# A change to a kernel

A Trainium2 kernel in raw Bass. Each change is traced through the code before it is run; then its result is given, and at the end why.

## The inputs

From the reference program:

~~~python
D_MODEL = 1024
BATCH = 1
SEQ = 1024
DEPTH = 2
N_MIXERS = 2
ROPE_THETA = 500000.0
NORM_EPS = 1e-6
Q_BLOCK = 128
MLA_HEADS = 16
MLA_Q_LORA = 384
MLA_KV_LORA = 256
MLA_NOPE = 64
MLA_ROPE = 32
MLA_V = 64
MLA_QK = MLA_NOPE + MLA_ROPE
MLA_DOWN = MLA_Q_LORA + MLA_KV_LORA + MLA_ROPE
DIFF_HEADS = 8
DIFF_HEAD_DIM = 64
DIFF_V = 2 * DIFF_HEAD_DIM
DIFF_ROPE = DIFF_HEAD_DIM // 4
DIFF_QK_WIDTH = DIFF_HEADS * 2 * DIFF_HEAD_DIM
DIFF_V_WIDTH = DIFF_HEADS * DIFF_V
DIFF_QKV = 2 * DIFF_QK_WIDTH + DIFF_V_WIDTH
D_FF = 2816
CONV_WIDTH = 3
N_MLA_LAYERS = (DEPTH + N_MIXERS - 1) // N_MIXERS
N_DIFF_LAYERS = DEPTH // N_MIXERS
kernel_name = 'hybrid_mla_diffattn_convffn_encoder'
_drawn_inputs = setup_inputs
def setup_inputs(seed: int = 0) -> dict:
    key = jax.random.key(seed)
    ks = jax.random.split(key, 24)
    f32 = jnp.float32
    def dense(k, lead, fan_in, fan_out):
        return jax.random.normal(k, lead + (fan_in, fan_out), f32) * fan_in ** -0.5
    def gain(k, shape):
        return 1.0 + 0.02 * jax.random.normal(k, shape, f32)
    na, nb = (N_MLA_LAYERS,), (N_DIFF_LAYERS,)
    return {
        'x': jax.random.normal(ks[0], (BATCH, SEQ, D_MODEL), f32),
        'positions': jnp.broadcast_to(jnp.arange(SEQ, dtype=jnp.int32), (BATCH, SEQ)),
        'attn_norm_g': gain(ks[1], (DEPTH, D_MODEL)),
        'ffn_norm_g': gain(ks[2], (DEPTH, D_MODEL)),
        'final_norm_g': gain(ks[3], (D_MODEL,)),
        'mla_w_down': dense(ks[4], na, D_MODEL, MLA_DOWN),
        'mla_q_norm_g': gain(ks[5], na + (MLA_Q_LORA,)),
        'mla_kv_norm_g': gain(ks[6], na + (MLA_KV_LORA,)),
        'mla_w_uq': dense(ks[7], na, MLA_Q_LORA, MLA_HEADS * MLA_QK),
        'mla_w_ukv': dense(ks[8], na, MLA_KV_LORA, MLA_HEADS * (MLA_NOPE + MLA_V)),
        'mla_w_o': dense(ks[9], na, MLA_HEADS * MLA_V, D_MODEL),
        'diff_w_qkv': dense(ks[10], nb, D_MODEL, DIFF_QKV),
        'diff_lam_q1': 0.1 * jax.random.normal(ks[11], nb + (DIFF_HEAD_DIM,), f32),
        'diff_lam_k1': 0.1 * jax.random.normal(ks[12], nb + (DIFF_HEAD_DIM,), f32),
        'diff_lam_q2': 0.1 * jax.random.normal(ks[13], nb + (DIFF_HEAD_DIM,), f32),
        'diff_lam_k2': 0.1 * jax.random.normal(ks[14], nb + (DIFF_HEAD_DIM,), f32),
        'diff_w_o': dense(ks[15], nb, DIFF_V_WIDTH, D_MODEL),
        'ffn_w_up': dense(ks[16], (DEPTH,), D_MODEL, 2 * D_FF),
        'ffn_conv_w': jax.random.normal(ks[17], (DEPTH, CONV_WIDTH, 2 * D_FF), f32) * CONV_WIDTH ** -0.5,
        'ffn_conv_b': 0.02 * jax.random.normal(ks[18], (DEPTH, 2 * D_FF), f32),
        'ffn_w_down': dense(ks[19], (DEPTH,), D_FF, D_MODEL),
    }
def setup_inputs(seed=0):
    import zlib
    import numpy as np
    out = dict(_drawn_inputs(seed))
    spreads = {}
    factors = {'final_norm_g': 26.928,
     'mla_q_norm_g': 8.0,
     'mla_kv_norm_g': 8.0,
     'diff_lam_k2': 146.992,
     'ffn_norm_g': 8.0,
     'diff_lam_q1': 14.074,
     'diff_lam_k1': 38.126,
     'diff_lam_q2': 25.392,
     'ffn_conv_b': 8.0,
     'diff_w_qkv': 3.197,
     'diff_w_o': 3.214}
    for name, (base, spread) in spreads.items():
        noise = np.random.default_rng([zlib.crc32(name.encode()), seed]).standard_normal(out[name].shape)
        drawn = base * np.exp(spread * noise) if base else spread * noise
        out[name] = __import__('jax').numpy.asarray(drawn.astype(out[name].dtype))
    for name, factor in factors.items():
        out[name] = (out[name] * factor).astype(out[name].dtype)
    return out
~~~

## The kernel

This version passes the check below. Parts that the changes do not touch are left out, as marked.

~~~python
import math
from contextlib import ExitStack
import numpy as np
import concourse.bass as bass
from concourse import mybir
F32 = mybir.dt.float32
F32R = mybir.dt.float32r
I32 = mybir.dt.int32
ACT = mybir.ActivationFunctionType
ALU = mybir.AluOpType
AX_X = mybir.AxisListType.X
P = 128
D_MODEL = 1024
SEQ = 1024
HALF = 512
KT = D_MODEL // P
QT = SEQ // P
NORM_EPS = 1e-6
# ... lines 19 to 25 left out
DIFF_HEADS, DIFF_DIM = 8, 64
DIFF_V = 2 * DIFF_DIM
DIFF_ROPE = DIFF_DIM // 4
# ... lines 29 to 32 left out
FT = D_FF // P
GROUPS = FT // 2
# ... lines 35 to 38 left out
V_CONV_B = V_CONV_W + 2 * 3 * 2 * FT
# ... lines 40 to 51 left out
C_IDENT, C_PAIR, C_ROPE = 0, P, 2 * P
# ... lines 53 to 62 left out
def need(eng, sem, count):
    if isinstance(count, int) and count <= 0:
        return
    eng.wait_ge(sem, count)
def flat(ap):
    return ap.rearrange("p a n -> p (a n)")
def by_half(buf, first=0):
    return lambda k, half: buf[:, first + k, half * HALF:(half + 1) * HALF]
class Norm:
    def __init__(self, sem, tag, n, width, stat, per_tile=False):
        self.n, self.width, self.stat, self.per_tile = n, width, stat, per_tile
        self.steps = [(k, h) for k in range(n) for h in range(2)] if per_tile else \
# ... lines 75 to 81 left out
    def sum_in(self, x, sq, acc, psum_sum, x_ready=None):
        self.x, self.sq, self.acc, self.psum_sum, self.x_ready = x, sq, acc, psum_sum, x_ready
    def scale_in(self, x, gain, hi, lo, scaled, psum_rstd, x_ready=None):
        self.x, self.gain, self.hi, self.lo = x, gain, hi, lo
        self.scaled, self.psum_rstd, self.x_ready = scaled, psum_rstd, x_ready
# ... lines 87 to 107 left out
def norm_act(act, nm, between=None):
    for i, (k, half) in enumerate(nm.steps):
        if between and i == nm.n:
            between()
        norm_high(act, nm, k, half)
# ... lines 113 to 116 left out
def norm_add(dve, nm, k):
    dve.wait_ge(nm.sq_ready, k + 1)
    if k == 0:
        ins = dve.tensor_copy(nm.acc, nm.sq[0])
    else:
        dve.wait_ge(nm.sq_added, k)
        ins = dve.tensor_tensor(nm.acc, nm.acc, nm.sq[k % len(nm.sq)], ALU.add)
    ins.then_inc(nm.sq_added, 1)
# ... lines 125 to 132 left out
    cols = slice(half * HALF, (half + 1) * HALF)
# ... lines 134 to 136 left out
    last = k - len(nm.scaled)
# ... lines 138 to 140 left out
    rstd = nm.psum_rstd[k % len(nm.psum_rstd)]
# ... lines 142 to 145 left out
    for k, half in nm.steps:
# ... lines 147 to 152 left out
def norm_pool(pool, nm, between=None):
    for i, (k, half) in enumerate(nm.steps):
        if between and i == nm.n:
            between()
        if k % 2 == 0:
            norm_low(pool, nm, k, half, nm.lo_even)
def norm_sum(pe, nm, ones, added=None):
    pe.wait_ge(nm.sq_added, nm.n if added is None else added)
    for t in range(QT):
        mm = pe.matmul(nm.psum_sum[:, t:t + 1], nm.acc[:, t * P:(t + 1) * P], ones[:, 0:1],
                       start=(t == 0), stop=(t == QT - 1), skip_group_check=True)
    mm.then_inc(nm.sq_summed, 1)
def norm_sum_last(pe, nm, ones, added):
    last = nm.sq[(nm.n - 1) % len(nm.sq)]
    for first, (squares, ready, count) in enumerate(((nm.acc, nm.sq_added, added), (last, nm.sq_ready, nm.n))):
# ... lines 168 to 183 left out
def norm_wait(pe, nm, k, half):
    pe.wait_ge(nm.hi_ready, nm.step_no(k, half) + 1)
    pe.wait_ge(nm.lo_odd if k % 2 else nm.lo_even, nm.lo_count(k, half))
def norm_done(eng, nm):
    eng.wait_ge(nm.scaled_ready, 2 * nm.n)
class WeightSlot:
    def __init__(self, sem, tag, space, used=None, count=lambda n: n, total=0):
        self.raw, self.hi, self.lo = space
        self.total = total
        self.loaded, self.hi_done, self.lo_done = sem(tag + "_loaded"), sem(tag + "_hi_done"), sem(tag + "_lo_done")
        self.used, self.count = used or sem(tag + "_used"), count
def weight_space(sb, tag, tiles=KT):
    return [sb(tag + part, [P, tiles, P], dt) for part, dt in (("_raw", F32), ("_hi", F32R), ("_lo", F32R))]
class Ahead:
    def __init__(self, slots, sources):
        self.slots, self.sources = slots, sources
    def load(self, sp, old):
        for w, last, source in zip(self.slots, old, self.sources):
            if last:
                sp.wait_ge(last.hi_done, last.total)
                sp.wait_ge(last.lo_done, last.total)
# ... lines 205 to 213 stand in the diff
    eng.dma_start(w.raw[:], source).then_inc(w.loaded, 16)
def split_high(act, w, n, used=None):
    act.wait_ge(w.loaded, 16 * (n + 1))
    if not (isinstance(n, int) and n == 0):
        act.wait_ge(w.used, w.count(n) if used is None else used)
    act.activation(w.hi[:], w.raw[:], ACT.Copy).then_inc(w.hi_done, 1)
def split_low(pool, w, n):
    pool.wait_ge(w.hi_done, n + 1)
    pool.tensor_tensor(w.lo[:], w.raw[:], w.hi[:].bitcast(F32), ALU.subtract).then_inc(w.lo_done, 1)
def wait_weight(pe, w, n):
    pe.wait_ge(w.hi_done, n + 1)
    pe.wait_ge(w.lo_done, n + 1)
def three_passes(pe, out, w_hi, w_lo, x_hi, x_lo, start, stop):
    pe.matmul(out, w_hi, x_hi, start=start, stop=False)
    pe.matmul(out, w_hi, x_lo, start=False, stop=False)
    return pe.matmul(out, w_lo, x_hi, start=False, stop=stop)
# ... lines 230 to 242 left out
    freq, turn, phase = [cst[:, C_ROPE + i:C_ROPE + i + 1] for i in range(3)]
# ... lines 244 to 266 left out
    for rows, table in ((slice(0, 32), diff_tables[0]), (slice(32, 64), diff_tables[1])):
        for q in (0, 64):
            act.activation(table[q:q + 32, :], r.ang[rows, :], ACT.Sin, scale=sign[rows, :]).then_inc(r.table_done, 1)
def project_phase(nc, tag, x, hh, hl, w_dram, cst, ones, attn_dram, outputs, x_dram, spill_dram, nm, out_norm, slots,
                  ahead):
    with ExitStack() as c:
        def sb(name, shape, dt):
            return c.enter_context(nc.sbuf_tensor(tag + name, shape, dt))
        def sem(name):
            return nc.alloc_semaphore(name=tag + name)
        o_raw = sb("o_raw", [P, KT, SEQ], F32) if outputs is None else outputs
        x_loaded, x_spilled = sem("x_loaded"), sem("x_spilled")
        o_loaded = [sem(f"o_loaded{k}") for k in range(KT)] if outputs is None else None
        o_hi, o_lo = sem("o_hi"), sem("o_lo")
        out_added = sem("out_added")
        warm = sb("warm", [P, 1], F32)
        acc = [c.enter_context(nc.psum_tensor(f"{tag}acc{s}", [P, SEQ], F32)) for s in range(2)]
        sq = [sb(f"sq{i}", [P, SEQ], F32) for i in range(2)]
        sq_acc = sb("sq_acc", [P, SEQ], F32)
        total = c.enter_context(nc.psum_tensor(tag + "total", [P, HALF], F32))
        out_norm.sum_in(lambda k: flat(x[:, bass.ds(k, 1), :]), [q[:] for q in sq], sq_acc[:], total[:, 0:QT])
        normed = nm is not None
        if normed:
            scaled = [nc.alloc_sbuf_tensor_at(f"{tag}scaled{i}", [P, SEQ], F32, offset=RAW_AT + 4 * SEQ * i)
                      for i in range(3)]
# ... lines 292 to 298 stand in the diff
            if outputs is None:
                for k in range(KT):
                    sp.dma_start(o_raw[:, k, :], attn_dram[k]).then_inc(o_loaded[k], 16)
            sp.dma_start(x[:], x_dram).then_inc(x_loaded, 16)
            def spill(m):
                sp.wait_ge(out_added, m + 1)
                sp.dma_start(spill_dram[:, bass.ds(m, 1), :], x[:, bass.ds(m, 1), :]).then_inc(x_spilled, 16)
# ... lines 306 to 311 left out
                spill(KT - 2 + s)
            sp.wait_ge(x_spilled, 16 * KT)
# ... lines 314 to 344 stand in the diff
                    split_low(pool, slots[s], i)
            ahead.split_low(pool)
        @block.vector
        def _(dve):
# ... lines 349 to 358 left out
            def add(i, s):
                m = 2 * i + s
                dve.wait_ge(slots[s].used, i + 1)
                xm = flat(x[:, bass.ds(m, 1), :])
                dve.tensor_tensor(xm, xm, acc[s][:], ALU.add).then_inc(out_added, 1)
            for s in range(2):
                add(0, s)
            def add_square(m, s):
# ... lines 367 to 377 stand in the diff
        def _(pe):
# ... lines 379 to 407 stand in the diff
        self.hi_done, self.lo_done, self.total, self.used, self.count = hi_done, lo_done, total, used, count
B11, B22, B21, T2, T1, T3, T4 = range(7)
B12 = T4
# ... lines 411 to 429 left out
        def sem(name):
            return nc.alloc_semaphore(name=f"up{layer}_{name}")
# ... lines 432 to 437 left out
        first, second = slice(0, 4), slice(4, 8)
        self.hi, self.lo = [{"A11": spaces[0][i][:, first, :], "A12": spaces[0][i][:, second, :],
                             "S3": spaces[1][i][:, first, :], "A22": spaces[1][i][:, second, :],
                             "S1": local[:, 0], "S2": local[:, 1], "S4": local[:, 2]}
                            for i, local in ((1, local_hi), (2, local_lo))]
        self.raw_loaded = [sem(f"raw_loaded{i}") for i in range(2)]
        self.summed, self.hi_done, self.lo_done = sem("summed"), sem("block_hi"), sem("block_lo")
        self.plain = [WeightSlot(sem, "plain0", spaces[0]), WeightSlot(sem, "plain1", [spaces[1][0], *value])]
    def block_raw(self, par, name):
        first, second = slice(0, 4), slice(4, 8)
# ... lines 448 to 477 left out
    def split_high(self, act, old):
        split_high(act, self.blocks.plain[1], 0)
        act.wait_ge(self.blocks.summed, 3)
        for name in ("S4", "S2", "S1"):
            block_high(act, self.blocks, 1, 1, name)
        act.wait_ge(old[0].used, old[0].count(old[0].total))
        split_high(act, self.blocks.plain[0], 0)
    def split_low(self, pool):
        add_sums(pool, self.blocks, 1, 1, 32)
        split_low(pool, self.blocks.plain[1], 0)
        for name in ("S4", "S2", "S1"):
            block_low(pool, self.blocks, 1, 1, name)
        split_low(pool, self.blocks.plain[0], 0)
def ffn_phase(nc, layer, x, x_out, x_dram, y_dram, up_dram, down_dram, vecs, cst, ones, nm, out_norm, blocks, spaces, ahead):
    tag = f"ffn{layer}_"
    with ExitStack() as c:
        def at(name, shape, dt, offset):
            return nc.alloc_sbuf_tensor_at(tag + name, shape, dt, offset=offset)
        def sem(name):
            return nc.alloc_semaphore(name=tag + name)
# ... lines 498 to 567 left out
        def groups(eng, step):
            step(0, 0, 1)
            step(1, 1, 1)
            with eng.Fori(1, (GROUPS - 1) // 2) as i:
                step(2 * i, 0, i + 1)
                step(2 * i + 1, 1, i + 1)
            step(GROUPS - 1, 0, (GROUPS + 1) // 2)
# ... lines 575 to 640 left out
        def _(act):
# ... lines 642 to 645 left out
            def t_high(t):
                for q in range(2):
                    n = T_STEPS.index((t, q))
                    act.wait_ge(t_done, n + 1)
                    if t == T4:
                        act.wait_ge(prod, 4)
                    act.activation(t_part(b_hi, t, q), t_raw(t, q), ACT.Copy).then_inc(t_hi, 1)
            def centre(s, q, par):
                act.activation(conv[:, s, :], value if s else gate(par), ACT.Identity,
                               bias=vec(V_CONV_B + 2 * FT * layer, s, q),
# ... lines 656 to 663 left out
            def copy_first(par, p):
                act.wait_ge(prod, product_no(p, "P1"))
                need(act, u2_done, p - 1)
                act.activation(s1, bank(BANK_A[par]), ACT.Copy).then_inc(s1_done, 1)
# ... lines 668 to 672 left out
            def cycle(p, par, m):
                act.wait_ge(summed, 4 * p)
# ... lines 675 to 683 stand in the diff
                if not is_last(p):
                    act.wait_ge(raw_loaded[1 - par], 32 * m)
                    need(act, prod, free(p + 1, "A11"))
                    block_high(act, blocks, p + 1, 1 - par, "A11")
# ... lines 688 to 693 stand in the diff
                    act.wait_ge(c21_done, p - 1)
# ... lines 695 to 739 left out
        def _(pool):
            def t_low(t):
                for q in range(2):
                    pool.wait_ge(t_hi, T_STEPS.index((t, q)) + 1)
                    pool.tensor_tensor(t_part(b_lo, t, q), t_raw(t, q), t_part(b_hi, t, q).bitcast(F32),
                                       ALU.subtract).then_inc(t_lo_pool, 1)
# ... lines 746 to 748 left out
            t_low(T1)
            def cycle(p, par, m):
                pool.wait_ge(lo_done, block_no(p, "S2"))
# ... lines 752 to 764 stand in the diff
                        block_low(pool, blocks, p + 1, 1 - par, name)
# ... lines 766 to 776 left out
                                       ALU.subtract).then_inc(d_lo, 1)
# ... lines 778 to 783 stand in the diff
            dve.wait_ge(nm.scaled_ready, 2 * KT)
# ... lines 785 to 787 left out
            def t_low(t):
                for q in range(2):
                    dve.wait_ge(t_hi, T_STEPS.index((t, q)) + 1)
                    dve.tensor_tensor(t_part(b_lo, t, q), t_raw(t, q), t_part(b_hi, t, q).bitcast(F32),
                                      ALU.subtract).then_inc(t_lo_dve, 1)
# ... lines 793 to 822 left out
            def cycle(p, par, m):
# ... lines 824 to 831 left out
                dve.tensor_tensor(bank(BANK_C[par]), v, bank(BANK_C[par]), ALU.add).then_inc(c12_done, 1)
# ... lines 833 to 836 left out
            t_low(T3)
            convolve(1, 0, 0)
            convolve(0, 0, 0)
# ... lines 840 to 846 stand in the diff
                    for half in range(2):
                        n = 2 * m + half
# ... lines 849 to 857 stand in the diff
        def _(pe):
            def passes(out, hi, lo, x_hi, x_lo, start, stop):
                pe.matmul(out, hi, x_hi, start=start, stop=False, skip_group_check=True)
                pe.matmul(out, hi, x_lo, start=False, stop=False, skip_group_check=True)
# ... lines 862 to 950 left out
        def sb(name, shape, dt):
            return c.enter_context(nc.sbuf_tensor(tag + name, shape, dt))
        def sem(name):
            return nc.alloc_semaphore(name=tag + name)
# ... lines 955 to 960 left out
        stat = [sb(f"stat{i}", [P, QT], F32) for i in range(3)]
# ... lines 962 to 965 left out
        acc = [psum(f"acc{s}", SEQ) for s in range(2)]
        total, spare = psum("total", HALF), psum("spare", HALF)
        rstd = psum("rstd", SEQ)
        total_cols = total[:, 0:QT]
        nm = Norm(sem, "mn", KT, D_MODEL, stat[0])
# ... lines 971 to 1099 left out
def mla_attention_phase(nc, lat, table, w_dram, cst, outputs, w, proj_ready, ahead):
    tag = "mat_"
    LAG_T, LAG_V = 2, 5
    HT = QT
    Q_SLOTS, V_SLOT, KV_SLOTS, SPLIT_SLOT = (0, 2), 4, (5, 6), 6
    with ExitStack() as c:
        def sb(name, shape, dt):
            return c.enter_context(nc.sbuf_tensor(tag + name, shape, dt))
        def sem(name):
            return nc.alloc_semaphore(name=tag + name)
        def psum(name, cols):
            return c.enter_context(nc.psum_tensor(tag + name, [P, cols], F32))
        q_hi = [sb(f"q_hi{b}", [P, SEQ], F32R) for b in range(2)]
        q_lo = [sb(f"q_lo{b}", [P, SEQ], F32R) for b in range(2)]
        q32 = sb("q32", [P, HALF], F32)
        v32 = sb("v32", [P, SEQ], F32)
        passed = sb("passed", [P, 1], F32)
# ... lines 1117 to 1123 left out
        row_sum = sb("row_sum", [P, 2 * HT], F32)
        inv_sum = sb("inv_sum", [P, 2 * HT], F32)
# ... lines 1126 to 1128 left out
        scores_ready, max_ready, shift_ready, exp_done, inv_ready, probs_scaled = [
            sem(n) for n in ("scores_ready", "max_ready", "shift_ready", "exp_done", "inv_ready",
                             "probs_scaled")]
# ... lines 1132 to 1134 left out
        proj_taken, proj_act, q_hi_done, q_lo_done, v_zero, passed_on = [
            sem(n) for n in ("proj_taken", "proj_act", "q_hi_done", "q_lo_done", "v_zero",
                             "passed_on")]
# ... lines 1138 to 1394 left out
def latent_attention(nc, space, weight_spaces, x_dram, pos_dram, down_dram, head_dram, table_dram, vecs, cst,
                     ones, ahead):
    def sem(name):
        return nc.alloc_semaphore(name=name)
    slots = [WeightSlot(sem, f"mdn_w{i}", weight_spaces[i], total=MLA_UNITS // 2) for i in range(2)]
# ... lines 1400 to 1402 left out
    with ExitStack() as c:
        def sb(name, shape, dt):
            return c.enter_context(nc.sbuf_tensor(name, shape, dt))
        lat = Latent(sb)
        table = sb("lat_table", [P, SEQ], F32)
        with nc.sbuf_tensor("mdn_hh", [P, KT, SEQ], F32R) as hh, nc.sbuf_tensor("mdn_hl", [P, KT, SEQ], F32R) as hl:
# ... lines 1409 to 1411 left out
def diff_attention_phase(nc, x, hh, hl, w_dram, table_dram, lam_dram, x_dram, attn_dram, vecs, cst, ones, nm, o_norm, slots,
                         proj_ready, ahead):
    tag = "dif_"
    LAG_V = 5
    HT = QT
    with ExitStack() as c:
        def sb(name, shape, dt):
            return c.enter_context(nc.sbuf_tensor(tag + name, shape, dt))
        def sem(name):
            return nc.alloc_semaphore(name=tag + name)
        def psum(name, cols):
            return c.enter_context(nc.psum_tensor(tag + name, [P, cols], F32))
        pt = sb("pt", [P, 4, QT, 2 * P], F32R)
        pt_hi, pt_lo = [pt[:, i] for i in (0, 1)], [pt[:, i] for i in (2, 3)]
        wkv, wq = slots
        cosine, sine = sb("cosine", [P, SEQ], F32), sb("sine", [P, SEQ], F32)
# ... lines 1428 to 1450 stand in the diff
        (proj_taken, v_hi_done, shuffled, cos_done, sine_done, rotated_ready, rot_hi, q_lo_done, k_lo_done) = [
            sem(n) for n in ("proj_taken", "v_hi_done", "shuffled", "cos_done", "sine_done",
                             "rotated", "rot_hi", "q_lo_done", "k_lo_done")]
        sums_taken = sem("sums_taken")
# ... lines 1455 to 1461 left out
        o_sum = o_ps[:, 2 * P:2 * P + QT]
        K0, K1, Q0, V0, V1, Q1, TURN0, TURN1 = range(8)
# ... lines 1464 to 1471 left out
        ROT = {K0: 0, K1: 1, Q0: 2, Q1: 3}
        SWAP_HALVES = [i ^ (DIFF_ROPE // 2) for i in range(32)]
# ... lines 1474 to 1524 left out
        def _(act):
# ... lines 1526 to 1534 left out
            def take_turned_v(h, use):
                act.wait_ge(proj_ready, bank(h, use) + 1)
                need(act, o_ready, 4 * h)
                tiles = slice(4 * (use - TURN0), 4 * (use - TURN0) + 4)
                act.activation(v_hi[:, tiles, :], proj_ps[:].rearrange("p (k m) -> p k m", m=P),
                               ACT.Copy).then_inc(v_hi_done, 1)
            def high_parts(h, parity, use):
                act.wait_ge(rotated_ready, 4 * h + (ROT[use] + 1))
                cols = slice(HALF, SEQ) if use in SECOND else slice(0, HALF)
# ... lines 1544 to 1553 stand in the diff
                act.activation(o_sq[:], o_out[:], ACT.Square).then_inc(o_norm.sq_ready, 1)
            def slot(h, parity, t, n, first, scores, more):
                if scores:
                    for m in range(2):
                        col = 2 * (t % 2) + m
# ... lines 1559 to 1575 stand in the diff
                    if first and t == 1:
                        act.wait_ge(x_stored, 16)
                    elif tm % 2 == 0:
# ... lines 1579 to 1596 left out
                if more:
# ... lines 1598 to 1610 left out
                    if t == 6:
                        high_parts(h + 1, 1 - parity, Q0)
                        take(h + 1, V1)
                    if t == 7 and not next_is_last(h):
                        split_high(act, wkv, 2 * h + 4, bank(h + 1, V1) + 1)
            norm_act(act, nm, lambda: split_high(act, wq, 0))
            for use in (K0, K1, Q0):
                take(0, use, DIFF_SCALE if use == Q0 else 1.0)
                high_parts(0, 0, use)
                if use == K1:
                    split_high(act, wkv, 1, bank(0, K1) + 1)
# ... lines 1622 to 1631 left out
        def _(pool):
            def by_cosine(h, use):
# ... lines 1634 to 1636 left out
                pool.tensor_tensor(by_cos[:], plain[:], cosine[:, half], ALU.mult).then_inc(cos_done, 1)
            def low_q(h, use):
                pool.wait_ge(rot_hi, 4 * h + (ROT[use] + 1))
                cols = slice(HALF, SEQ) if use == Q1 else slice(0, HALF)
# ... lines 1641 to 1661 stand in the diff
                    low_q(h, Q1)
                if more:
# ... lines 1664 to 1670 left out
                    if t == 4:
                        by_cosine(h + 1, Q0)
                    if t == 6:
                        low_q(h + 1, Q0)
                    if t == 7 and not next_is_last(h):
                        split_low(pool, wkv, 2 * h + 4)
            norm_pool(pool, nm, lambda: split_low(pool, wq, 0))
            pool.wait_ge(tables_loaded, 32)
            for use in (K0, K1, Q0):
                by_cosine(0, use)
                if use == K1:
                    split_low(pool, wkv, 1)
            low_q(0, Q0)
            split_low(pool, wkv, 2)
            every_slot(pool, slot)
            ahead.split_low(pool)
        @block.vector
        def _(dve):
# ... lines 1689 to 1714 stand in the diff
                dve.wait_ge(v_hi_done, 2 * h + (use - TURN0 + 1))
# ... lines 1716 to 1735 stand in the diff
                        dve.wait_ge(scores_ready, 2 * n + (m + 1))
                        dve.tensor_reduce(neg_max[:, col:col + 1], s_ps[m][:], AX_X, ALU.max,
                                          negate=True).then_inc(max_ready, 1)
# ... lines 1739 to 1753 stand in the diff
                        part = (slice(None), slice(4 * half, 4 * half + 4), slice((tm % 2) * P, (tm % 2 + 1) * P))
                        dve.tensor_tensor(pt_lo[(tm // 2) % 2][part], turn_ps[half][:].rearrange("p (k m) -> p k m", m=P),
# ... lines 1756 to 1761 stand in the diff
                    low_key(h + 1, 1 - parity, K0)
                if more and t == 5:
                    low_key(h + 1, 1 - parity, K1)
            norm_dve(dve, nm)
            dve.wait_ge(lam_loaded, 64)
            dve.tensor_tensor(lam_prod[:], lam[:, 0:4:2, :], lam[:, 1:4:2, :], ALU.mult).then_inc(lam_step, 1)
            dve.wait_ge(lam_step, 1)
            dve.tensor_reduce(lam_dot[:], lam_prod[:], AX_X, ALU.add).then_inc(lam_step, 1)
# ... lines 1770 to 1776 left out
            dve.scalar_tensor_tensor(neg_lam[:], lam_dot[:, 1:2], -LAM_INIT, lam_dot[:, 0:1], ALU.add,
# ... lines 1778 to 1784 stand in the diff
            def project(h, use, w, content):
                half = use in SECOND
                cols = slice(half * HALF, (half + 1) * HALF)
                wait_weight(pe, w, content)
                need(pe, proj_taken, bank(h, use))
                for k in range(KT):
                    if isinstance(h, int) and h == 0 and use in (K0, K1):
                        norm_wait(pe, nm, k, int(half))
# ... lines 1793 to 1875 left out
        rstd = c.enter_context(nc.psum_tensor(tag + "rstd", [P, SEQ], F32))
# ... lines 1877 to 1893 left out
def encoder_trunk(nc, x, pos, vecs_in, consts_in, mla_down, mla_heads, mla_o, up0, down0, diff_qkv,
# ... lines 1895 to 1899 left out
    with ExitStack() as c:
        def sb(name, shape, dt):
            return c.enter_context(nc.sbuf_tensor(name, shape, dt))
# ... lines 1903 to 1916 left out
        def slots(tag, totals, used=None, counts=(lambda n: n, lambda n: n)):
# ... lines 1918 to 1925 left out
        def norm(name, width=D_MODEL, per_tile=False):
# ... lines 1927 to 1936 left out
        hh, hl = sb("hh", [P, KT, SEQ], F32R), sb("hl", [P, KT, SEQ], F32R)
# ... lines 1938 to 1944 left out
        with nc.sbuf_tensor("x_first", [P, KT, SEQ], F32) as x_first:
# ... lines 1946 to 2033 left out
~~~

## The check

Each version is built for the chip and then run in the instruction-level simulator with its race detector on. The run must end, and the outputs must be finite and agree with the reference within bounds. A version can fail by a data race, a semaphore race, a deadlock, NaN or inf, wrong values, a read of memory that it has not written, or a refusal by the build. The simulator fills memory that was never written with NaN and refuses most reads of bytes that still belong to an earlier tile. The race detector takes semaphore waits and drains, with what follows from them, as order. Queue order serves between TensorE's matmuls and transposes, except in the row-tile case below; on another engine it does not order a compute instruction's write after an earlier compute instruction's read, whatever the distance. It also counts as data races, when nothing orders them, two engines on one PSUM bank and 32-partition quadrant, reads included; two matmuls from different row tiles of one tiling mode into one bank and quadrant; and two Pool instructions in which different Q7 cores both read or both write the same 16 partitions, the cores being counted from each operand's start partition. A wait on an engine's compute instruction covers its earlier compute instructions. Most reads of SBUF or PSUM bytes last written under another tensor's name are refused, padding included.

## Change 1, to the kernel above

~~~diff
--- before.py
+++ after.py
@@ -205,9 +205,11 @@
             sp.dma_start(w.raw[:], source).then_inc(w.loaded, 16)
     def split_high(self, act, old):
         act.wait_ge(old[0].used, old[0].count(old[0].total))
-        split_high(act, self.slots[0], 0)
+        for w in self.slots:
+            split_high(act, w, 0)
     def split_low(self, pool):
-        split_low(pool, self.slots[0], 0)
+        for w in self.slots:
+            split_low(pool, w, 0)
 def load_weight(eng, w, n, source):
     need(eng, w.hi_done, n)
     need(eng, w.lo_done, n)
@@ -292,7 +294,7 @@
             rstd = c.enter_context(nc.psum_tensor(tag + "rstd", [P, SEQ], F32))
             nm.scale_in(lambda k: o_raw[:, k, :], lambda k: 1.0 - LAM_INIT,
                         by_half(hh), by_half(hl), [q[:] for q in scaled],
-                        [rstd[:], acc[1][:]], x_ready=lambda e, k: e.wait_ge(o_loaded[k], 16))
+                        [rstd[:]], x_ready=lambda e, k: e.wait_ge(o_loaded[k], 16))
         block = c.enter_context(nc.Block())
         @block.sync
         def _(sp):
@@ -314,31 +316,28 @@
         @block.scalar
         def _(act):
             if normed:
-                norm_act(act, nm, lambda: split_high(act, slots[1], 0))
+                norm_act(act, nm)
             else:
                 for k in range(KT):
                     act.activation(hh[:, k, 0:HALF], o_raw[:, k, 0:HALF], ACT.Copy).then_inc(o_hi, 1)
-                split_high(act, slots[1], 0)
                 for k in range(KT):
                     act.activation(hh[:, k, HALF:SEQ], o_raw[:, k, HALF:SEQ], ACT.Copy).then_inc(o_hi, 1)
             act.activation(warm[:], ones[:, 0:1], ACT.Sqrt)
             def square(m, s):
                 act.wait_ge(out_added, m + 1)
                 act.activation(sq[s][:], out_norm.x(m), ACT.Square).then_inc(out_norm.sq_ready, 1)
+            square(0, 0)
             with act.Fori(1, KT // 2) as i:
                 for s in range(2):
                     split_high(act, slots[s], i)
-                    square(2 * i + (s - 2), s)
-            square(KT - 2, 0)
+                    square(2 * i + (s - 1), 1 - s)
             ahead.split_high(act, slots)
             square(KT - 1, 1)
             norm_root(act, out_norm)
         @block.gpsimd
         def _(pool):
             if normed:
-                norm_pool(pool, nm, lambda: split_low(pool, slots[1], 0))
-            else:
-                split_low(pool, slots[1], 0)
+                norm_pool(pool, nm)
             pool.memset(sq_acc[:], 0.0).then_inc(out_norm.sq_added, 1)
             with pool.Fori(1, KT // 2) as i:
                 for s in range(2):
@@ -367,11 +366,11 @@
                 dve.wait_ge(out_norm.sq_ready, m + 1)
                 dve.wait_ge(out_norm.sq_added, m + 1)
                 dve.tensor_tensor(sq_acc[:], sq_acc[:], sq[s][:], ALU.add).then_inc(out_norm.sq_added, 1)
+            add_square(0, 0)
             with dve.Fori(1, KT // 2) as i:
                 for s in range(2):
-                    add_square(2 * i + (s - 2), s)
+                    add_square(2 * i + (s - 1), 1 - s)
                     add(i, s)
-            add_square(KT - 2, 0)
             norm_mean(dve, out_norm)
             norm_rstd(dve, out_norm)
         @block.tensor
@@ -379,29 +378,33 @@
             ident = cst[:, C_IDENT:C_IDENT + P]
             if normed:
                 norm_spread(pe, nm, ident)
-            def unit(i, s, first):
-                w = slots[s]
-                wait_weight(pe, w, i)
-                if not first:
-                    pe.wait_ge(out_added, 2 * i + s - 1)
-                elif normed and s == 1:
-                    norm_done(pe, nm)
+            def column(s, half, k):
+                w, cols = slots[s], slice(half * HALF, (half + 1) * HALF)
+                return three_passes(pe, acc[s][:, cols], w.hi[:, k, :], w.lo[:, k, :], hh[:, k, cols], hl[:, k, cols],
+                                    k == 0, k == KT - 1)
+            def first_units():
+                for s in range(2):
+                    wait_weight(pe, slots[s], 0)
+                for k, half in (nm.steps if normed else [(k, half) for half in range(2) for k in range(KT)]):
+                    if normed:
+                        norm_wait(pe, nm, k, half)
+                    else:
+                        pe.wait_ge(o_lo, KT * half + k + 1)
+                    for s in range(2):
+                        mm = column(s, half, k)
+                        if (k, half) == (KT - 1, 1):
+                            mm.then_inc(slots[s].used, 1)
+            def unit(i, s):
+                wait_weight(pe, slots[s], i)
+                pe.wait_ge(out_added, 2 * i + s - 1)
                 for half in range(2):
-                    cols = slice(half * HALF, (half + 1) * HALF)
                     for k in range(KT):
-                        if first and s == 0:
-                            if normed:
-                                norm_wait(pe, nm, k, half)
-                            else:
-                                pe.wait_ge(o_lo, KT * half + k + 1)
-                        mm = three_passes(pe, acc[s][:, cols], w.hi[:, k, :], w.lo[:, k, :],
-                                          hh[:, k, cols], hl[:, k, cols], k == 0, k == KT - 1)
-                mm.then_inc(w.used, 1)
-            for s in range(2):
-                unit(0, s, True)
+                        mm = column(s, half, k)
+                mm.then_inc(slots[s].used, 1)
+            first_units()
             with pe.Fori(1, KT // 2) as i:
                 for s in range(2):
-                    unit(i, s, False)
+                    unit(i, s)
             norm_sum_last(pe, out_norm, ones, KT)
 class LastUse:
     def __init__(self, hi_done, lo_done, total, used, count):
@@ -675,9 +678,7 @@
                 need(act, prod, free(p, "S3"))
                 block_high(act, blocks, p, par, "S3")
                 begin = isinstance(p, int) and p == 1
-                if begin:
-                    t_high(T4)
-                else:
+                if not begin:
                     copy_first(par, p)
                 act.wait_ge(conv_done[0], p)
                 act.activation(conv[:, 0, :], conv[:, 0, :], ACT.Silu).then_inc(silu_done, 1)
@@ -688,6 +689,8 @@
                     act.wait_ge(summed, 4 * p + 3)
                     need(act, prod, free(p + 1, "S4"))
                     block_high(act, blocks, p + 1, 1 - par, "S4")
+                if begin:
+                    t_high(T4)
                 need(act, prod, free(p, "A22"))
                 block_high(act, blocks, p, par, "A22")
                 if not begin:
@@ -752,13 +755,13 @@
                 pool.tensor_tensor(block_raw(par, "S3"), block_raw(par, "A11"), block_raw(par, "A21"),
                                    ALU.subtract).then_inc(summed, 1)
                 block_low(pool, blocks, p, par, "S3")
-                if isinstance(p, int) and p == 1:
-                    t_low(T4)
                 if not is_last(p):
                     pool.wait_ge(lo_done, block_no(p, "S3"))
                     add_sums(pool, blocks, p + 1, 1 - par, 32 * m)
                     block_low(pool, blocks, p + 1, 1 - par, "A11")
                     block_low(pool, blocks, p + 1, 1 - par, "S4")
+                if isinstance(p, int) and p == 1:
+                    t_low(T4)
                 block_low(pool, blocks, p, par, "A22")
                 if not is_last(p):
                     for name in ("A12", "S2", "S1"):
@@ -778,6 +781,8 @@
             groups(pool, step)
             if ahead:
                 ahead.split_low(pool)
+            for k in range(KT - 1):
+                norm_add(pool, out_norm, k)
         @block.vector
         def _(dve):
             norm_dve(dve, nm)
@@ -840,7 +845,7 @@
             t_block(T4)
             cycles(dve, cycle)
             finish(PAIRS - 1, 1)
-            def add_down(g, last=False):
+            def add_down(g):
                 for m in range(KT):
                     if isinstance(g, int) and g == 0:
                         dve.wait_ge(x_back[m], 16)
@@ -849,9 +854,7 @@
                         dve.wait_ge(acc_ready, ADDS * g + (n + 1))
                         xm = x_out[:, m, half * HALF:(half + 1) * HALF]
                         dve.tensor_tensor(xm, xm, bank(DOWN_BANKS[n % NACC]), ALU.add).then_inc(acc_added, 1)
-                    if last and m >= 1:
-                        norm_add(dve, out_norm, m - 1)
-            groups(dve, lambda g, s, m: add_down(g, isinstance(g, int) and g == GROUPS - 1))
+            groups(dve, lambda g, s, m: add_down(g))
             norm_mean(dve, out_norm)
             norm_rstd(dve, out_norm)
         @block.tensor
@@ -1428,23 +1431,24 @@
         q_hi, q_lo = sb("q_hi", [P, 2, SEQ], F32R), sb("q_lo", [P, 2, SEQ], F32R)
         key = [sb(f"key{b}", [P, 2, SEQ], F32R) for b in range(2)]
         plain, by_cos = [sb(n, [P, HALF], F32) for n in ("plain", "by_cos")]
-        rotated = [sb(f"rotated{i}", [P, HALF], F32) for i in range(2)]
+        rotated = [sb(f"rotated{i}", [P, HALF], F32) for i in range(4)]
         v32 = sb("v32", [P, SEQ], F32)
         v_hi, v_lo = [sb(n, [P, QT, DIFF_V], F32R) for n in ("v_hi", "v_lo")]
         p0 = [sb(f"p0{i}", [P, SEQ], F32) for i in range(2)]
         p1 = [sb(f"p1{i}", [P, SEQ], F32) for i in range(2)]
         o_out = sb("o_out", [P, SEQ], F32)
         neg_max = sb("neg_max", [P, 4], F32)
-        row_sum, inv_sum = sb("row_sum", [P, 4], F32), sb("inv_sum", [P, 4], F32)
-        passed, through = sb("passed", [P, 1], F32), sb("through", [P, 1], F32)
+        sum0, sum1 = sb("sum0", [P, 2 * HT], F32), sb("sum1", [P, 2], F32)
+        inv1, ratio, eps_row = sb("inv1", [P, 2], F32), sb("ratio", [P, 2], F32), sb("eps_row", [P, HT], F32)
+        through = sb("through", [P, 1], F32)
         lam = sb("lam", [P, 4, DIFF_DIM], F32)
         lam_prod, lam_dot, neg_lam = sb("lam_prod", [P, 2, DIFF_DIM], F32), sb("lam_dot", [P, 2], F32), sb("neg_lam", [P, 1], F32)
         s_ps = [psum(f"s{i}", SEQ) for i in range(2)]
         turn_ps = [psum(f"turn{i}", HALF) for i in range(2)]
         o_ps, proj_ps = psum("o", HALF), psum("proj", HALF)
-        (scores_ready, max_ready, exp_done, inv_ready, passed_on, p1_scaled, mixed) = [
-            sem(n) for n in ("scores_ready", "max_ready", "exp_done", "inv_ready", "passed_on",
-                             "p1_scaled", "mixed")]
+        (scores_ready, max_ready, exp_done, inv_ready, ratio_ready, eps_ready, mixed) = [
+            sem(n) for n in ("scores_ready", "max_ready", "exp_done", "inv_ready", "ratio_ready",
+                             "eps_ready", "mixed")]
         (turned, pt_hi_done, pt_lo_done, o_ready, o_taken, o_stored, x_stored) = [
             sem(n) for n in ("turned", "pt_hi_done", "pt_lo_done", "o_ready", "o_taken", "o_stored",
                              "x_stored")]
@@ -1544,10 +1548,10 @@
                 for m in range(2):
                     rows = slice(64 * m, 64 * m + 64)
                     if use in (K0, K1):
-                        mm = act.activation(key[parity][rows, m, cols], rotated[ROT[use] % 2][rows, :], ACT.Copy)
+                        mm = act.activation(key[parity][rows, m, cols], rotated[ROT[use]][rows, :], ACT.Copy)
                     else:
                         for z in range(2):
-                            mm = act.activation(q_hi[64 * z:64 * z + 64, m, cols], rotated[ROT[use] % 2][rows, :], ACT.Copy)
+                            mm = act.activation(q_hi[64 * z:64 * z + 64, m, cols], rotated[ROT[use]][rows, :], ACT.Copy)
                 mm.then_inc(rot_hi, 1)
             def square_head(h):
                 act.wait_ge(o_taken, 4 * h)
@@ -1559,17 +1563,17 @@
                         act.wait_ge(max_ready, 2 * n + (m + 1))
                         if m == 0:
                             need(act, turned, 2 * n - 2)
+                        total = sum1[:, t % 2:t % 2 + 1] if m else sum0[:, parity * HT + t:parity * HT + t + 1]
                         act.activation((p0, p1)[m][t % 2][:], s_ps[m][:], ACT.Exp,
-                                       bias=neg_max[:, col:col + 1],
-                                       accum_out=row_sum[:, col:col + 1]).then_inc(exp_done, 1)
+                                       bias=neg_max[:, col:col + 1], accum_out=total).then_inc(exp_done, 1)
+                        if m == 0 and t == 3:
+                            take_turned_v(h, TURN0)
                 if t % 2 == 1 and not (first and t < LAG_V):
                     p, q0 = 4 * h + (t - LAG_V) // 2, ((t - LAG_V) // 2) % 4 * 2 * P
                     act.wait_ge(o_ready, p + 1)
                     if t == LAG_V:
                         need(act, o_stored, 16 * h)
                     act.activation(o_out[:, q0:q0 + 2 * P], o_ps[:, 0:2 * P], ACT.Copy).then_inc(o_taken, 1)
-                if scores and t == 3:
-                    take_turned_v(h, TURN0)
                 if not (first and t == 0) and (scores or t == 0):
                     m, tm = n - 1, (t - 1) % HT
                     pair = 4 * h + (t - 1) // 2
@@ -1641,21 +1645,13 @@
                 for m in range(2):
                     rows = slice(64 * m, 64 * m + 64)
                     for z in range(2):
-                        pool.tensor_tensor(q_lo[64 * z:64 * z + 64, m, cols], rotated[ROT[use] % 2][rows, :],
+                        pool.tensor_tensor(q_lo[64 * z:64 * z + 64, m, cols], rotated[ROT[use]][rows, :],
                                            q_hi[rows, m, cols].bitcast(F32), ALU.subtract) \
                             .then_inc(q_lo_done, 1)
                         pool.wait_ge(q_lo_done, 8 * h + (4 * (use == Q1) + 2 * m + z + 1))
             def slot(h, parity, t, n, first, scores, more):
                 if not scores:
                     return
-                col = 2 * (t % 2)
-                pool.wait_ge(inv_ready, n + 1)
-                if not (first and t == 0):
-                    pool.wait_ge(passed_on, n)
-                pool.tensor_tensor(passed[:], inv_sum[:, col:col + 1], inv_sum[:, col:col + 1],
-                                   ALU.mult).then_inc(passed_on, 1)
-                pool.tensor_scalar(p1[t % 2][:], p1[t % 2][:], inv_sum[:, col + 1:col + 2], neg_lam[:, 0:1],
-                                   ALU.mult, ALU.mult).then_inc(p1_scaled, 1)
                 if t == 0:
                     by_cosine(h, Q1)
                 if t == 2:
@@ -1689,26 +1685,26 @@
             def shuffle(h, use):
                 dve.wait_ge(proj_taken, bank(h, use) + 1)
                 if use in (K0, K1):
-                    need(dve, q_lo_done, 8 * h - (4 if use == K0 else 0))
+                    need(dve, k_lo_done, 2 * h - (1 if use == K0 else 0))
                 else:
-                    need(dve, k_lo_done, 2 * h + (1 if use == Q0 else 2))
+                    need(dve, q_lo_done, 8 * h - (4 if use == Q0 else 0))
                 need(dve, let_through, 4 * h + ROT[use])
                 dve.tensor_tensor(through[:], plain[:, 0:1], plain[:, 0:1], ALU.add).then_inc(let_through, 1)
-                dve.stream_shuffle(rotated[ROT[use] % 2][:], plain[:], SWAP_HALVES).then_inc(shuffled, 1)
+                dve.stream_shuffle(rotated[ROT[use]][:], plain[:], SWAP_HALVES).then_inc(shuffled, 1)
             def rotate(h, use):
                 half = slice(HALF, SEQ) if use in SECOND else slice(0, HALF)
                 r = 4 * h + (ROT[use] + 1)
                 dve.wait_ge(shuffled, r)
-                dve.tensor_tensor(rotated[ROT[use] % 2][:], rotated[ROT[use] % 2][:], sine[:, half], ALU.mult).then_inc(sine_done, 1)
+                dve.tensor_tensor(rotated[ROT[use]][:], rotated[ROT[use]][:], sine[:, half], ALU.mult).then_inc(sine_done, 1)
                 dve.wait_ge(cos_done, r)
                 dve.wait_ge(sine_done, r)
-                dve.tensor_tensor(rotated[ROT[use] % 2][:], rotated[ROT[use] % 2][:], by_cos[:], ALU.add).then_inc(rotated_ready, 1)
+                dve.tensor_tensor(rotated[ROT[use]][:], rotated[ROT[use]][:], by_cos[:], ALU.add).then_inc(rotated_ready, 1)
             def low_key(h, parity, use):
                 dve.wait_ge(rot_hi, 4 * h + (ROT[use] + 1))
                 cols = slice(HALF, SEQ) if use == K1 else slice(0, HALF)
                 for m in range(2):
                     rows, other = slice(64 * m, 64 * m + 64), slice(64 - 64 * m, 128 - 64 * m)
-                    mm = dve.tensor_tensor(key[parity][other, m, cols], rotated[ROT[use] % 2][rows, :],
+                    mm = dve.tensor_tensor(key[parity][other, m, cols], rotated[ROT[use]][rows, :],
                                            key[parity][rows, m, cols].bitcast(F32), ALU.subtract)
                 mm.then_inc(k_lo_done, 1)
             def low_v(h, use):
@@ -1716,20 +1712,20 @@
                 tiles = slice(4 * (use - TURN0), 4 * (use - TURN0) + 4)
                 dve.tensor_tensor(v_lo[:, tiles, :], proj_ps[:].rearrange("p (k m) -> p k m", m=P),
                                   v_hi[:, tiles, :].bitcast(F32), ALU.subtract).then_inc(proj_taken, 1)
-            def take_sums(h):
+            def take_sums(h, parity):
+                cols = slice(HT * parity, HT * parity + HT)
+                need(dve, sums_taken, h - 1)
+                dve.scalar_tensor_tensor(eps_row[:], sum0[:, cols], NORM_EPS, sum0[:, cols], ALU.mult,
+                                         ALU.mult).then_inc(eps_ready, 1)
+                dve.wait_ge(eps_ready, h)
                 dve.wait_ge(o_norm.sq_summed, h)
-                dve.tensor_scalar(o_norm.stat[:, bass.ds(QT * h - QT, QT)], o_sum, 1.0 / o_norm.width, NORM_EPS,
-                                  ALU.mult, ALU.add).then_inc(sums_taken, 1)
+                dve.scalar_tensor_tensor(o_norm.stat[:, bass.ds(QT * h - QT, QT)], o_sum, 1.0 / o_norm.width,
+                                         eps_row[:], ALU.mult, ALU.add).then_inc(sums_taken, 1)
             def slot(h, parity, t, n, first, scores, more):
                 if t == LAG_V and not first:
-                    take_sums(h)
+                    take_sums(h, 1 - parity)
                 turn = not (first and t == 0) and (scores or t == 0)
-                if turn:
-                    tm = (t - 1) % HT
-                    col = 2 * (tm % 2)
-                    dve.wait_ge(p1_scaled, n)
-                    dve.scalar_tensor_tensor(p0[tm % 2][:], p0[tm % 2][:], inv_sum[:, col:col + 1], p1[tm % 2][:],
-                                             ALU.mult, ALU.add).then_inc(mixed, 1)
+                tm = (t - 1) % HT
                 if scores:
                     for m in range(2):
                         col = 2 * (t % 2) + m
@@ -1739,15 +1735,19 @@
                     turning = (h, Q1) if t == 1 else (h + 1, {2: K0, 3: K1, 5: Q0}[t]) if more and t in (2, 3, 5) else None
                     if turning:
                         shuffle(*turning)
-                    if t == 4:
-                        low_v(h, TURN1)
-                        if more:
-                            rotate(h + 1, K1)
-                    col = 2 * (t % 2)
-                    dve.wait_ge(exp_done, 2 * n + 2)
-                    dve.reciprocal(inv_sum[:, col:col + 2], row_sum[:, col:col + 2]).then_inc(inv_ready, 1)
                     if t == 3:
                         low_v(h, TURN0)
+                    b, col = t % 2, parity * HT + t
+                    dve.wait_ge(exp_done, 2 * n + 2)
+                    dve.reciprocal(inv1[:, b:b + 1], sum1[:, b:b + 1]).then_inc(inv_ready, 1)
+                    dve.wait_ge(inv_ready, n + 1)
+                    dve.scalar_tensor_tensor(ratio[:, b:b + 1], sum0[:, col:col + 1], neg_lam[:, 0:1],
+                                             inv1[:, b:b + 1], ALU.mult, ALU.mult).then_inc(ratio_ready, 1)
+                    dve.wait_ge(ratio_ready, n + 1)
+                    dve.scalar_tensor_tensor(p0[b][:], p1[b][:], ratio[:, b:b + 1], p0[b][:],
+                                             ALU.mult, ALU.add).then_inc(mixed, 1)
+                    if more and t == 4:
+                        rotate(h + 1, K1)
                 if turn:
                     for half in range(2):
                         dve.wait_ge(pt_hi_done, 2 * n + (half - 1))
@@ -1756,6 +1756,8 @@
                                           pt_hi[(tm // 2) % 2][part].bitcast(F32), ALU.subtract).then_inc(pt_lo_done, 1)
                 if not scores:
                     return
+                if t == 3:
+                    low_v(h, TURN1)
                 if turning and t != 3:
                     rotate(*turning)
                 if more and t == 4:
@@ -1778,7 +1780,7 @@
                                      ALU.subtract).then_inc(lam_step, 1)
             dve.wait_ge(lam_step, 3)
             every_slot(dve, slot)
-            take_sums(DIFF_HEADS)
+            take_sums(DIFF_HEADS, 1)
             norm_rstd(dve, o_norm)
         @block.tensor
         def _(pe):
~~~

### Trace

1. The hunks in order.
 - `Ahead.split_high`/`split_low`: every slot in `self.slots`, not only slot 0.
 - Project phase: `psum_rstd` drops `acc[1]`; the slot 1 splits leave Activation and Pool; squares and `add_square` shift by one; PE gets `column`, `first_units` and `unit`, and `norm_done` goes.
 - FFN: T4's high and low parts come after S4; `norm_add` moves from Vector to Pool.
 - Differential attention: `rotated` grows 2 to 4; `sum0`, `sum1`, `inv1`, `ratio`, `eps_row` replace `row_sum`, `inv_sum`, `passed`; Pool scaling goes; `mixed` moves into its own slot; `take_sums` gains an eps term; both `low_v` calls and TURN0 move earlier.

2. Squares in the project phase. `square(0, 0)`, then `square(2 * i + (s - 1), 1 - s)`. For i=1 this gives m=1 in sq[1] and m=2 in sq[0]; for i=2, m=3 and 4; for i=3, m=5 and 6. After that comes m=7 in sq[1]. Vector adds m=0 to 6. `sq_added` goes 1 (memset) to 8, and `norm_sum_last(..., KT)` expects 8 with last buffer sq[7%2]=sq[1]. Counts agree.

3. Can `square(m)` overwrite a buffer still being added? It waits `out_added >= m + 1`. Vector's order is add_square(1), add m=2, add_square(2), add m=3, so add of m follows add_square(m-1), and hence add_square(m-2). `out_added` covers the read.

4. Does that order deadlock? At i=1, s=1, Activation's square(2) waits for out_added 3, which is add(1,0) after add_square(1). That needs square(1), issued before. add(1,0) needs slot 0 `used` 2, from PE unit(1,0), which waits only for content 1 and out_added 1. At i=3, s=1, square(6) waits for 7, from add(3,0), after add_square(5). The chain always moves backward.

5. `first_units`: steps (k, half), each for s=0 and 1. Four accumulation groups are open, in acc[0] and acc[1] with one 2 KiB bank per half, so no `start` clears another group's bits. The Trainium skill's PSUM page makes a first matmul clear only its own bank. The last step is (7, 1) in both orders, so `used` rises once per slot. `norm_done` guarded `acc[1]` as an rstd buffer; that buffer is no longer lent out. `unit(i, s)` waits `2 * i + s - 1`: for (1,0) 1, for (3,1) 6, exactly the prior add from acc[s].

6. `[rstd[:]]` has length 1. The visible index is `k % len(nm.psum_rstd)`; the spread's own wait is left out. The readers are outside PE, so serialising them makes no visible cycle.

7. `Ahead` splitting slot 1: its wait is still only `old[0].used`. When it follows differential attention, bank order V1=4, Q1=5 puts the last wq use after wkv's. Activation itself must consume Q1 and the turned V through `proj_ready` before its tail, so PE's reads are behind it. Pool follows `hi_done`.

8. Who else splits content 0 of a second slot? In differential attention `norm_act(act, nm, lambda: split_high(act, wq, 0))` and its Pool twin remain. If the list handed to the FFN contains both wkv and wq, wq is split twice, `hi_done` runs one ahead, and `load_weight` could overwrite raw under a split. The list is built in lines left out, so whether it holds one slot or two is not shown. This stays an open risk, not a finding.

9. FFN: T4 moves behind S4 of p+1. T4 pairs with A22 by the block names, and A22's split already stood after that S4 in the steady cycle. The silu waits for `conv_done[0]`, from `convolve(0, 0, 0)` ahead of `t_block(T4)`. The exact product table is left out. No cycle appears in print.

10. `norm_add` on Pool: `tensor_copy` and an SBUF add, legal there. It performs k=0 to 6 and gives sq_added 7, as before. Each add waits `sq_added >= k`, which orders the accumulator across cores too. It stands after `ahead.split_low`; a deadlock would need Activation to square several tiles before `ahead.split_high`. That tail is left out.

11. `rotated` with four buffers, indexed 0..3 by ROT. Reuse waits: K0 of head h needs k_lo_done 2h-1, K1 2h, Q0 q_lo_done 8h-4, Q1 8h. Each is exactly the same buffer's previous low part, and those follow `rot_hi`. Growth is 4 KiB plus small columns; no total can be formed.

12. Mixed probabilities. ratio = sum0 * neg_lam / sum1 and p0 += ratio * p1, which is sum0 times the old result. Squares scale by sum0², and `eps_row` is NORM_EPS * sum0², so the norm cancels the factor. At t=5 of head h `take_sums(h, 1 - parity)` picks the previous head; the final call takes head 7, parity 1. `eps_row` reuse waits for sums_taken h-1 and its read for eps_ready h. Only o_sum is in PSUM.

13. Reuse of the columns, tile n, b=n%2. `inv1` write: the read at n-2 is covered by ratio_ready n-1. `ratio` write: the stt at n-2 is covered by the pt_hi_done wait in slot n-1, which follows PE's turn, which follows mixed. `sum1` and `sum0`: Activation's write waits `max_ready`, after Vector's reads. p0 and p1: the wait on turned 2n-2 covers the stt at n-2. `mixed` still rises once per tile.

14. Turned V: Vector's `low_v(h, TURN0)` now precedes the exp_done wait, and Activation takes TURN0 between exp m=0 and m=1; m=1 needs only max_ready, already given. `low_v(h, TURN1)` at the end of slot 3 needs Activation's TURN1 take before slot 4's exp. That line is left out. The old order allowed either place.

15. Weighing: every printed count closes. The riskiest new access is the in-place `p0[b]` mix, closed by the exp_done wait before it and the turned wait before reuse. Open on unseen lines are the slot list of `Ahead`, Activation's FFN tail and the TURN1 take. The forecast is a pass, with moderate confidence.

Verdict before the run: it passes the check (chance of passing: 62 in 100).

### Result

The version failed with a data race.

~~~text
RaceCondition: Single-core race (core 0)
READ(weights1_raw) without proper synchronization with prior op WRITE(weights1_raw) that updates qkv_w1_loaded to 32, but this READ only waited on qkv_w1_loaded >= 16. The prior op is SDMA packets on HWDGE queue of SP (qSPDynamicHW) engines 0,1,2,3,4,5,6,7,8,9,10,11,12,13,14,15 (#180 on engine 0).
Prior Instruction I-8101 :  SP DMACopy wait:S[qkv_w1_lo_done]>=1 out=[dt.float32@weights1_raw_set:[[1024, 128], [1, 1024]]] in=[dt.float32@in_diff_qkv_set+393216:[[1024, 128], [1, 1024]]] queue=qSPDynamicHW mode=Copy oob_is_err=True cce_op=AluOpType.bypass single_packet=False ant_dge_precooked=True  update:S[qkv_w1_loaded]+=16
Current Instruction I-9328 :  PL TensorTensor wait:S[qkv_w1_hi_done]>=1 out=[dt.float32r@weights1_lo_set:[[1024, 128], [1, 1024]]] in=[dt.float32@weights1_raw_set:[[1024, 128], [1, 1024]], dt.float32@weights1_hi_set:[[1024, 128], [1, 1024]]] op=AluOpType.subtract  update:S[qkv_w1_lo_done]++1
Prior Instruction Traceback:
  File
~~~

## Trying a fix

Step 8 found this. Pool's I-9328 needs only `qkv_w1_hi_done` 1, and is likely the leftover `split_low(pool, wq, 0)`. `Ahead` had already raised `qkv_w1_lo_done` to 1, so SP's I-8101 reloads `weights1_raw`, taking `qkv_w1_loaded` to 32. Content 0 needs one split pair.

~~~diff
--- before.py
+++ after.py
@@ -1618,5 +1618,5 @@
                     if t == 7 and not next_is_last(h):
                         split_high(act, wkv, 2 * h + 4, bank(h + 1, V1) + 1)
-            norm_act(act, nm, lambda: split_high(act, wq, 0))
+            norm_act(act, nm)
             for use in (K0, K1, Q0):
                 take(0, use, DIFF_SCALE if use == Q0 else 1.0)
@@ -1671,5 +1671,5 @@
                     if t == 7 and not next_is_last(h):
                         split_low(pool, wkv, 2 * h + 4)
-            norm_pool(pool, nm, lambda: split_low(pool, wq, 0))
+            norm_pool(pool, nm)
             pool.wait_ge(tables_loaded, 32)
             for use in (K0, K1, Q0):
~~~

With the leftover pair gone, `wq` content 0 is split once, by `Ahead`, and each reload again follows the one high part and the one low part of the previous content. PE still finds both counts at 1. No space is added. The later head loop has not been shown to run: the earlier TURN0 take and the order around TURN1 rest on left-out PE and Activation lines and could still fail, so confidence is moderate. Chance of passing: 72 in 100.

The patched version failed with a data race.

~~~text
PsumBankConflict: PSUM bank conflict (core 0): DVE READ(do_rstd) and the earlier PE WRITE(do_rstd) both use PSUM bank 5, partitions 0-31, and nothing orders them: the earlier instruction is PE instruction #10194 and engine DVE is only synchronized with PE instructions through #10186. Two engines may not access one 2048-byte PSUM bank within the same 32-partition quadrant at the same time, reads included and whether or not their bytes overlap (here partitions 0-127 on PE and 0-127 on DVE): the bank is one single-ported RAM per partition and the hardware does not arbitrate. On trn2 the NEFF runs to completion and NRT reports TRAINIUM_NC_ERROR_TYPE_PSUM_COLLISION (NRT_EXEC_COMPLETED_WITH_ERR, code 1004), a colliding read can return corrupted data and a colliding Activation or DVE write is mostly dropped; measured for every pairing of a PE write, an Activation read or write and a DVE read or write in one block, clean across quadrants and across banks. Order the two with a semaphore wait, or put them on different banks. (neuron-cc's scheduler fences such pairs, in a pass concourse does no
~~~

### A second try, on top of the first

The first fault is gone: this run reports the `do_` project phase. That phase also hid a slip of change 1. DVE reads `do_rstd`, bank 5, synchronized through PE #10186, while PE #10194 has already written that bank. `norm_spread` writes a new `rstd` for each tile, and the change cut its list from `rstd`, `acc[1]` to `rstd` alone. Its left-out wait likely still allows two tiles in flight, so PE overwrites the single buffer before DVE has read it. To keep two tiles in flight, a second buffer outside `acc[1]` is needed, since `first_units` opens `acc[1]` without `norm_done`. Widening `total` to `SEQ` gives one: its sums come only in `norm_sum_last`, after every `norm_wait`. Putting `acc[1]` back would need that wait again and hold up the paired first units.

~~~diff
--- before.py
+++ after.py
@@ -286,5 +286,5 @@
         sq = [sb(f"sq{i}", [P, SEQ], F32) for i in range(2)]
         sq_acc = sb("sq_acc", [P, SEQ], F32)
-        total = c.enter_context(nc.psum_tensor(tag + "total", [P, HALF], F32))
+        total = c.enter_context(nc.psum_tensor(tag + "total", [P, SEQ], F32))
         out_norm.sum_in(lambda k: flat(x[:, bass.ds(k, 1), :]), [q[:] for q in sq], sq_acc[:], total[:, 0:QT])
         normed = nm is not None
@@ -295,5 +295,5 @@
             nm.scale_in(lambda k: o_raw[:, k, :], lambda k: 1.0 - LAM_INIT,
                         by_half(hh), by_half(hl), [q[:] for q in scaled],
-                        [rstd[:]], x_ready=lambda e, k: e.wait_ge(o_loaded[k], 16))
+                        [rstd[:], total[:]], x_ready=lambda e, k: e.wait_ge(o_loaded[k], 16))
         block = c.enter_context(nc.Block())
         @block.sync
~~~

Two buffers again alternate by tile, as before the change, and `acc[1]` stays free for `first_units`. The PSUM total is 4 banks for `acc`, 2 for `total` and 2 for `rstd`, exactly 8. PE reaches the sums only after `norm_wait` on the last step, which likely covers Vector's last read of `total`. The remaining risks are the full PSUM and Pool's `norm_add` in the second FFN. Passing is likely. Chance of passing: 80 in 100.

The patched version passed the check.

The pass confirms that removing the duplicate `wq` splits and lending `total` as a second `rstd` buffer clears both races in the simulator; the patched version was not run on a chip. Both are cures and add no wait. The cost is one more bank, so `acc`, `total` and `rstd` fill all 8. That `norm_spread` lets two tiles be in flight was a guess at left-out lines, which the passing run fits but does not show.

## Why change 1 failed

The rule is in the code: a done count of n must mean n distinct contents. Formerly the differential phase's own split brought the `wq` counts to 1, so SP could not reload before it. A chip could be harmed too: by the code, the repeated split can read partly or wholly content 1 and rewrite the content 0 parts. Chip behaviour was not run.

The second rule: a list of buffers may be no shorter than the number of tiles that its writer may have in flight. Before the change `psum_rstd` held `rstd` and `acc[1]`, picked by `k % len(nm.psum_rstd)`, so neighbouring tiles lay in different banks. With one entry each tile shared the same banks, and the conflict shows that PE's wait did not hold it behind Vector's read. The Trainium skill's PSUM page says that the hardware does not arbitrate such a pair.

The trace in hindsight. Step 8 named the first fault and then set it aside as "an open risk", while step 15 claimed "every printed count closes". The count for `wq` had not closed.

The printed code leaned one way. `Ahead.load` zips over several slots, and the old split methods picked out `self.slots[0]`. The diff extends them to all slots and, in the same change, removes the slot 1 content 0 splits from the project phase. In the differential phase no content 0 split of `wkv` is printed among its own splits, while `split_high(act, wq, 0)` is: the old division, slot 0 ahead and slot 1 by the consumer. Only one of the two consumers was adapted to the new one. Step 7 checked only the earlier users of the old slot, not the later split by the new owner.

Step 6 saw the `rstd` list shrink and looked only for a cycle. It took the serialising for granted, although it said that the spread's own wait is left out. A shorter list needs a proof that the writer waits for the previous tile's reads, and no printed line gave one.

The recounted numbers of steps 2, 4 and 11 stand.

To carry over. When a shared helper takes over a step that its callers used to do, check every consuming phase for the old call; a step done twice lets a completion count release a buffer that the second execution still reads. When a list of buffers gets shorter, check the writer's wait, not only the index.
